# A change to a kernel

A Trainium2 kernel in raw Bass. Each change is traced through the code before it is run; then its result is given, and at the end why.

## The inputs

From the reference program:

~~~python
D_MODEL = 2048
BATCH = 1
SEQ = 256
DEPTH = 2
FFN_HIDDEN = ((8 * D_MODEL + 3 * 256 - 1) // (3 * 256)) * 256
SC_WIDTH = D_MODEL // 2
SC_KERNEL = 3
DN_HEADS = 8
DN_HEAD_DIM = 128
DN_WIDTH = DN_HEADS * DN_HEAD_DIM
DN_CONV = 4
DN_CHUNK = 64
HY_WIDTHS = [SC_WIDTH, SC_WIDTH, SC_WIDTH, 3 * DN_WIDTH, DN_WIDTH, DN_HEADS, DN_HEADS]
HY_COLS = sum(HY_WIDTHS)
NSA_HEADS = 16
NSA_KV_HEADS = 4
NSA_HEAD_DIM = 128
NSA_KV_WIDTH = NSA_KV_HEADS * NSA_HEAD_DIM
CMP_BLOCK = 32
CMP_STRIDE = 16
CMP_HIDDEN = 2 * NSA_HEAD_DIM
SEL_BLOCK = 64
N_SELECT = 16
WINDOW = 512
SEL_Q_BLOCK = 16
WIN_Q_BLOCK = 128
NSA_WIDTHS = [NSA_HEADS * NSA_HEAD_DIM] + [NSA_KV_WIDTH] * 6 + [3 * NSA_HEADS]
NSA_COLS = sum(NSA_WIDTHS)
ATTN_SCALE = NSA_HEAD_DIM ** -0.5
ROPE_THETA = 10000.0
LN_EPS = 1e-5
NORM_EPS = 1e-6
NEG_INF = -1e30
DEEPNORM_ALPHA = (2 * DEPTH) ** 0.25
DEEPNORM_BETA = (8 * DEPTH) ** -0.25
N_EVEN = (DEPTH + 1) // 2
N_ODD = DEPTH // 2
~~~

The reference program's inputs, by name, type and shape:

~~~text
x: float32 [1, 256, 2048]
positions: int32 [1, 256]
ln_mix_g: float32 [2, 2048]
ln_mix_b: float32 [2, 2048]
ln_ffn_g: float32 [2, 2048]
ln_ffn_b: float32 [2, 2048]
ffn_w_in: float32 [2, 2048, 11264]
ffn_w_out: float32 [2, 5632, 2048]
hy_w_in: float32 [1, 2048, 7184]
sc_conv_w: float32 [1, 3, 1024]
dn_conv_w: float32 [1, 4, 3072]
dn_a_log: float32 [1, 8]
dn_dt_bias: float32 [1, 8]
dn_norm_w: float32 [1, 128]
hy_w_out: float32 [1, 2048, 2048]
nsa_w_in: float32 [1, 2048, 5168]
cmp_pos_k: float32 [1, 32, 128]
cmp_w1_k: float32 [1, 4096, 256]
cmp_w2_k: float32 [1, 256, 128]
cmp_pos_v: float32 [1, 32, 128]
cmp_w1_v: float32 [1, 4096, 256]
cmp_w2_v: float32 [1, 256, 128]
nsa_w_out: float32 [1, 2048, 2048]
~~~

## The kernel

This version passes the check below. Parts that the changes do not touch are left out, as marked.

~~~python
from contextlib import ExitStack
import numpy as np
import concourse.bass as bass
from concourse import mybir
F32 = mybir.dt.float32
F32R = mybir.dt.float32r
I32 = mybir.dt.int32
ALU = mybir.AluOpType
ACT = mybir.ActivationFunctionType
AX = mybir.AxisListType
ds = bass.ds
P = 128
D = 2048
KT = D // P
SEQ = 256
NT = SEQ // P
# ... lines 17 to 19 left out
CH = 512
# ... lines 21 to 23 left out
NH, NG = 16, 4
# ... lines 25 to 27 left out
NCMP = SEQ // STRIDE - CMPB // STRIDE + 1
# ... lines 29 to 43 left out
def at(c, i=None, per=0):
    return c if i is None else i * per + c
class Plan:
    def __init__(self):
        self.slab, self.chunk = {}, {}
        s = c = 0
        for name, slabs, chunks in (
            ("qkv", 24, 6), ("ba", 1, 1), ("sc", 24, 6), ("z0", 4, 1), ("z1", 4, 1), ("out0", 16, 0),
            ("ffn0", 88, 22), ("fout0", FT, 0),
            ("vs", 4, 1), ("kc", 4, 1), ("vc", 4, 1), ("gates", 1, 1), ("w1k", 4, 1), ("kvk", 4, 1), ("w1v", 4, 1), ("kv", 8, 2),
            ("q", 16, 4), ("out1", 16, 0),
            ("ffn1", 88, 22), ("fout1", FT, 0),
        ):
            self.slab[name], self.chunk[name] = s, c
            s, c = s + slabs, c + chunks
def trunk(nc, x_in, positions, ln_mix_g, ln_mix_b, ln_ffn_g, ln_ffn_b, ffn_w_in, ffn_w_out,
# ... lines 60 to 63 left out
    S, C = plan.slab, plan.chunk
    ctx = ExitStack()
    with ctx:
        def sem(name):
            return ctx.enter_context(nc.semaphore(name))
        place = [16512]
        def sb(name, shape, dt=F32, offset=None):
            size = 4 * int(np.prod(shape[1:]))
            if offset is None:
                offset = place[0]
                place[0] += (size + 31) // 32 * 32
            return nc.alloc_sbuf_tensor_at(name, shape, dt, offset=offset)
        raw = sb("raw", [P, RAW_SLOTS, 2048])
        w_hi = sb("w_hi", [P, HL_SLOTS, 1024], F32R)
        w_lo = sb("w_lo", [P, HL_SLOTS, 1024], F32R)
# ... lines 79 to 84 stand in the diff
        a_hi = sb("a_hi", [P, 4, SEQ], F32R)
        a_lo = sb("a_lo", [P, 4, SEQ], F32R)
        big_at = place[0]
        big = sb("big", [P, 12288])
        yt_at = place[0]
        yt = sb("yt", [P, KT, SEQ])
        gb_at = place[0]
        gb = sb("gb", [P, 2, D])
        ident = sb("ident", [P, P])
        ones = sb("ones", [P, P])
        upper = sb("upper", [P, P])
        neg_lower = sb("neg_lower", [P, P])
        blk_mask = sb("blk_mask", [P, len(BLOCKS), P])
        on_blocks = sb("on_blocks", [P, 4, 2 * BASE])
        low_half = sb("low_half", [P, 6])
        pick_blocks = sb("pick_blocks", [P, NCG])
        pick_gates = sb("pick_gates", [P, 3 * NH])
        lnT = sb("lnT", [P, 2, KT])
        stats = sb("stats", [P, NT, 4, 6])
        mv = sb("mv", [P, NT, 2])
        rstd = sb("rstd", [P, NT])
        nmr = sb("nmr", [P, NT])
        eps_ln = sb("eps_ln", [P, 1])
        eps_nm = sb("eps_nm", [P, 1])
        half_pi = sb("half_pi", [P, 1])
        sm = sb("sm", [P, 16, 16])
        misc_w = sb("misc_w", [P, 136])
        used = 0
        def part(n, shape_str=None, **kw):
            nonlocal used
            v = big[:, used:used + n]
            used += n
            assert used <= 12288
            return v.rearrange(shape_str, **kw) if shape_str else v
        qkvT = part(24 * SEQ, "p (f t) -> p f t", f=24)
# ... lines 120 to 125 left out
        vT_flat = big[:, 16 * SEQ:24 * SEQ]
        gb_flat = gb[:, :, :].rearrange("p a n -> p (a n)")
        dn_more = sb("dn_more", [P, 3, 2048], offset=x_at)
        row_more = sb("row_more", [P, SEQ + P], offset=a_at)
        beta_feature, gc_row = row_more[P - 32:P, 0:SEQ], row_more[0:NT * DNH, SEQ:SEQ + P]
# ... lines 131 to 146 left out
        base_in = sb("base_in", [P, 16, 2 * BASE], offset=a_at + 4 * 512)
        base_out = base_flat[:, 1536:2048].rearrange("p (m c) -> p m c", m=16)
        conv_in = gb_flat[:, 0:2048].rearrange("p (a f t) -> p a f t", a=2, f=4)
        conv_out = gb_flat[:, 2048:3072].rearrange("p (f t) -> p f t", f=4)
        ba_out = yt[:, KT - 1, :]
        norm_sq, norm_q = (gb_flat[:, n:n + 512].rearrange("p (h d) -> p h d", h=4) for n in (3072, 3584))
        hT = big[:, 0:FT * SEQ].rearrange("p (f t) -> p f t", f=FT)
# ... lines 154 to 156 left out
        used = 0
        qT = part(NH * SEQ, "p (h t) -> p h t", h=NH)
        ksT = part(2 * NG * SEQ, "p (b h t) -> p b h t", b=2, h=NG)
        gates_out = ksT[:, 0, 0, :]
        vs = part(2 * NT * 512, "p (b t n) -> p b t n", b=2, t=NT)
        kcT = part(2 * NG * SEQ, "p (b h t) -> p b h t", b=2, h=NG)
# ... lines 163 to 181 left out
        sc_more = sb("sc_more", [P, 2048], offset=a_at)
        sc_buf = [[base[:, 1024 * n:1024 * n + 1024] for n in range(2)] for base in (gb_flat, sc_more)]
        pT_buf = [gb_flat[:, 2048 + 1024 * n:3072 + 1024 * n].rearrange("p (k m) -> p k m", k=2) for n in range(2)]
        kc_flat = kcT.rearrange("p b h t -> p (b h t)")
# ... lines 186 to 188 left out
        gates = sm[:, 8:14, :].rearrange("p a b -> p (a b)").rearrange("p (t n) -> p t n", t=NT)
        blk_at = (gb_at, big_at)
        blk = [sb(f"blk{b}", [P, CMPB, 2 * NCG], F32R, offset=blk_at[b]) for b in range(2)]
        SLOT = 4 * 2048
        spare_at = [big_at + SLOT * k for k in range(6)] + [a_at] + [at_ + SLOT * k for at_ in (yt_at, xt_at, xt_at + 2 * SLOT) for k in range(2)]
        spare_hi = [sb(f"spare_hi{k}", [P, 1024], F32R, offset=v) for k, v in enumerate(spare_at)]
        spare_lo = [sb(f"spare_lo{k}", [P, 1024], F32R, offset=v + SLOT // 2) for k, v in enumerate(spare_at)]
# ... lines 196 to 201 stand in the diff
        half_used = sem("half_used")
        a_hi_ready, a_lo_ready = sem("a_hi_ready"), sem("a_lo_ready")
        pair_free = [sem(f"pair_free{n}") for n in range(2)]
        sp_ready = [sem(f"sp_ready{n}") for n in range(4)]
        sp_free = [sem(f"sp_free{n}") for n in range(4)]
        x_in_sem, xt_in, small_in, nsa_in, w2_in = sem("x_in_sem"), [sem(f"xt_in{q}") for q in range(8)], sem("small_in"), sem("nsa_in"), sem("w2_in")
        gb_in, out_done = sem("gb_in"), sem("out_done")
        consts, pool_chain, x_scaled = sem("consts"), sem("pool_chain"), sem("x_scaled")
        dve, act_done = sem("dve"), sem("act_done")
        var_ready, std_ready, nmr_ready, x_normed = sem("var_ready"), sem("std_ready"), sem("nmr_ready"), sem("x_normed")
        xt_hi_ready, xt_lo_ready = sem("xt_hi_ready"), sem("xt_lo_ready")
        stage_free, silu_done = sem("stage_free"), sem("silu_done")
        hT_ready = sem("hT_ready")
        bank_whole, xT_ready, yt_by_act, yt_by_dve = sem("bank_whole"), sem("xT_ready"), sem("yt_by_act"), sem("yt_by_dve")
        ident_ready, out_ready = sem("ident_ready"), sem("out_ready")
        out_by_pool = sem("out_by_pool")
        base_in_ready = sem("base_in_ready")
        gc_row_ready, gc_out, gc_in, beta_out, beta_in = sem("gc_row_ready"), sem("gc_out"), sem("gc_in"), sem("beta_out"), sem("beta_in")
        for_act, for_pe, from_act, gb_free = sem("for_act"), sem("for_pe"), sem("from_act"), sem("gb_free")
        block = ctx.enter_context(nc.Block())
        def pair(c):
            return bank[2 * (c % 2)], bank[2 * (c % 2) + 1]
# ... lines 224 to 232 left out
        for t, hh in units:
            uses([("kk", t, hh), ("kq", t, hh)])
# ... lines 235 to 269 left out
        N_GATES = 3 * NH
# ... lines 271 to 277 left out
        def wait_sp(eng, name, i=None, per=0):
            eng.wait_ge(sp_ready[K[name] % 4], at(K[name] // 4 + 1, i, per // 4))
# ... lines 280 to 301 left out
        def weights_of(h):
            if h in spared:
                return spare_hi[spared[h]][:, :], spare_lo[spared[h]][:, :]
            return w_hi[:, h % HL_SLOTS, :], w_lo[:, h % HL_SLOTS, :]
# ... lines 306 to 349 left out
        def _(sp):
            def slab(s, src, view, i=None, per=0):
                if s >= RAW_SLOTS:
                    sp.wait_ge(w_lo_ready, at(2 * (s - RAW_SLOTS) + 2, i, 2 * per))
# ... lines 354 to 358 left out
            def small(name, w):
                lo = w.shape[-1] - P
                slab(S[name], w[:, lo:lo + P].rearrange("(k p) n -> p k n", p=P),
                     lambda v: v.rearrange("p (k n) -> p k n", k=KT))
            def chunk(s, w, col, i=None, per=0):
                for quad in range(4):
                    slab(s + quad, cols(w, quad, col), as_in, i, per)
# ... lines 366 to 378 left out
            for p in range(8):
                quad, hf = divmod(p, 2)
# ... lines 381 to 383 left out
                sp.dma_start(as_in(raw[:, quad, :])[:, 2 * hf:2 * hf + 2, :], cols(w, quad, slice(3 * SC, 3 * SC + CH))[:, 2 * hf:2 * hf + 2, :])\
                  .then_inc((slab_in if hf else first_in)[quad], 16)
# ... lines 386 to 430 left out
        def _(pool):
# ... lines 432 to 507 left out
            if stop != "l0":
# ... lines 509 to 518 left out
                pool.tensor_tensor(v, v, gb[:, 1, cols], ALU.add).then_inc(out_by_pool, 1)
# ... lines 520 to 528 left out
        def _(act):
            h_next = [0]
            def halves(count, i=None, per=0):
                for _ in range(count):
# ... lines 533 to 537 left out
                    elif h % 2 == 0:
                        act.wait_ge(slab_in[h // 2 % RAW_SLOTS], at(16 * (h // 2 // RAW_SLOTS + 1), i, 2 * per))
                    if before_in_slot[h] is not None:
                        act.wait_ge(half_used, at(before_in_slot[h] + 1, i, per))
                    if h in all_split:
                        act.wait_ge(a_lo_ready, all_split[h])
                    if h in gates_halves:
                        src = half_of(h).rearrange("p (k n) -> p k n", n=P)[:, :, P - N_GATES:]
                        act.activation(gates_of(h)[:, :, 0:N_GATES], src, ACT.Copy).then_inc(w_hi_ready, 1)
                    else:
                        act.activation(weights_of(h)[0], half_of(h), ACT.Copy).then_inc(w_hi_ready, 1)
# ... lines 549 to 553 left out
            def chunk_in(c, i=None, per=0):
                act.wait_ge(half_used, at(chunk_end[c], i, 16 * per))
                return pair(c)
            def early_split(name, kt):
# ... lines 558 to 561 left out
                act.activation(xt_hi[:, kt, :], outer_src(name)[:, kt, :], ACT.Copy).then_inc(a_hi_ready, 1)
# ... lines 563 to 569 left out
            def outer(name, n):
                src = outer_src(name)
                def split(kt, i=None):
                    act.wait_ge(half_used, at(2 * (S[name] + kt) - 6, i, 8))
                    col = kt if i is None else ds(i * 4 + kt, 1)
                    s_ = src[:, col, :]
                    act.activation(a_hi[:, kt % 4, :], s_, ACT.Copy).then_inc(a_hi_ready, 1)
                def quad(kt, i=None):
# ... lines 578 to 608 left out
            def turned_hi(n, t, q):
# ... lines 610 to 614 left out
                act.activation(xt_hi[:, kts, tok], yt[:, kts, tok], ACT.Copy).then_inc(xt_hi_ready, 1)
# ... lines 616 to 637 left out
            def ffn(layer):
                c0 = C[f"ffn{layer}"]
                def gate(c, n, i=None):
                    b = chunk_in(c, i, 2)
                    if n:
                        act.wait_ge(pair_free[(c - 1) % 2], at((c - 1) // 2 + 1, i, 2))
                    for t in range(NT):
                        ins = act.activation(sg[:, t, :], b[t][:, :], ACT.Silu)
                    ins.then_inc(pair_free[c % 2], 1)
# ... lines 647 to 660 left out
            def last_cols(name, n):
                return sp_bank(name)[:, 0:SEQ].rearrange("p (t m) -> p t m", t=NT)[:, :, P - n:]
            halves(1)
            for p in range(8):
                act.wait_ge(xt_in[p], 16)
                act.activation(xt_hi[:, 2 * p:2 * p + 2, :], yt[:, 2 * p:2 * p + 2, :], ACT.Copy).then_inc(xt_hi_ready, 1)
                if p < 7:
                    halves(1)
            def qkv_turn(k, i=None):
# ... lines 670 to 681 stand in the diff
            act.activation(ba_out, chunk_in(C["ba"])[0][:, 0:SEQ], ACT.Copy).then_inc(pair_free[C["ba"] % 2], 1)
            n_from = [0]
            def done(ins):
                n_from[0] += 1
                ins.then_inc(from_act, 1)
            def square(u):
                act.activation(norm_sq, qkvT[:, 2 * u:2 * u + 2, :].rearrange("p f (a t) -> p (f a) t", a=2),
# ... lines 689 to 697 left out
            for j in range(2):
                for n in range(3):
                    m = 3 * j + n
                    if m == 0:
                        halves(8)
                        wait_sp(act, ("ba",))
                        act.activation(sm[:, 0:NT, :], last_cols(("ba",), 2 * DNH), ACT.Copy).then_inc(sp_free[K[("ba",)] % 4], 1)
# ... lines 705 to 724 left out
                    if n == 0:
                        c = C["sc"] + 3 * j
                        b = chunk_in(c)
                        act.wait_ge(stage_free, 7 + j)
                        for a in range(2):
                            ins = act.activation(conv_in[:, j, 2 * a:2 * a + 2, :],
                                                 b[a][:, :].rearrange("p (f t) -> p f t", f=2), ACT.Copy)
                        ins.then_inc(pair_free[c % 2], 1)
# ... lines 733 to 739 left out
            def put(name, dst, n=512):
                wait_sp(act, name)
                act.activation(dst, sp_bank(name)[:, 0:n].rearrange("p (h d) -> p h d", h=4), ACT.Copy)\
                   .then_inc(sp_free[K[name] % 4], 1)
            def z_out(j):
                c = C["z0"] + j
                b = chunk_in(c)
                for t in range(NT):
                    ins = act.activation(z_tok[:, t, 4 * j:4 * j + 4, :], b[t][:, :].rearrange("p (h d) -> p h d", h=4), ACT.Silu)
                ins.then_inc(pair_free[c % 2], 1)
# ... lines 750 to 773 left out
            for n in range(len(BLOCKS)):
                for t, hh in units:
                    if n == len(BLOCKS) - 1:
                        name = ("g", t, n, hh)
                        wait_sp(act, name)
                        act.activation(tiles_of(t, hh)[5][H:, :, 0:H], in_halves(sp_bank(name))[H:], ACT.Copy)\
# ... lines 780 to 785 left out
                if n < len(BLOCKS) - 1:
                    halves(1)
                    for t, hh in units:
                        name, T = ("tT", t, n, hh), tiles_of(t, hh)[3]
                        if n == len(BLOCKS) - 2:
                            wait_sp(act, name)
                            act.activation(T[0:H, :, 0:H], in_halves(sp_bank(name))[0:H], ACT.Copy).then_inc(sp_free[K[name] % 4], 1)
# ... lines 793 to 826 left out
            late_halves("out0", KT)
# ... lines 828 to 832 left out
            def rotary_tables():
                act.wait_ge(for_act, 23)
                for r, n in ((slice(0, P), slice(0, 2)), (slice(0, NCG), slice(2, 3))):
# ... lines 836 to 839 left out
                    act.activation(sv[:, :, half_n:], angle[r, n, :], ACT.Sin)
                    done(act.activation(cv[:, :, half_n:], turns[r, n, :], ACT.Sin, bias=half_pi[r], scale=-1.0))
            def keep_values(n, c):
                b = chunk_in(c)
                for t in range(NT):
                    ins = act.activation(vs[:, n, t, :], b[t][:, :], ACT.Copy)
                ins.then_inc(pair_free[c % 2], 1)
# ... lines 847 to 856 stand in the diff
            halves(8)
            keys_or_values(1, C["vc"])
            halves(2)
            c = C["gates"]
            act.activation(gates_out[0:2 * N_GATES], chunk_in(c)[0][0:2 * N_GATES, 0:SEQ], ACT.Copy).then_inc(pair_free[c % 2], 1)
            halves(4)
            wait_sp(act, ("gates",))
# ... lines 864 to 869 left out
            def put_sums(c):
                act.activation(cmp_h[0:2 * NCG], chunk_in(c)[0][0:2 * NCG, 0:CMPH], ACT.Copy).then_inc(pair_free[c % 2], 1)
            def rope_stage(c, n_for):
                b = chunk_in(c)
                act.wait_ge(for_act, n_for)
                for t in range(NT):
                    ins = act.activation(rope_in[:, t, :], b[t][:, :], ACT.Copy)
                ins.then_inc(pair_free[c % 2], 1)
# ... lines 878 to 892 left out
            act.activation(vcmp[0:NCMP], sp_bank(name)[0:NCMP, :].rearrange("p (g d) -> p g d", g=NG), ACT.Copy)\
# ... lines 894 to 912 left out
            def compressed_T(g, t):
                name = ("cT", g, t)
                wait_sp(act, name)
                act.activation(pT_cmp[0:NCMP], sp_bank(name)[0:NCMP, :], ACT.Copy).then_inc(sp_free[K[name] % 4], 1)
            def branches_T(g, t):
                for b in range(2):
                    for k in range(t + 1):
                        name = ("pT", g, t, b, k)
                        wait_sp(act, name)
                        act.activation(pT_buf[b][:, k, :], sp_bank(name)[:, :], ACT.Copy).then_inc(sp_free[K[name] % 4], 1)
# ... lines 923 to 967 left out
            late_halves("out1", KT)
# ... lines 969 to 976 left out
        def _(dv):
            h_next = [0]
            n_own, n_pe, n_act = [0], [0], [0]
            def own(ins, i=None, per=0):
                n_own[0] += 1
                ins.then_inc(dve, 1)
                dv.wait_ge(dve, at(n_own[0], i, per))
# ... lines 984 to 994 left out
            def halves(count, i=None, per=0):
                for _ in range(count):
# ... lines 997 to 999 left out
                    hi, lo = weights_of(h)
                    src = half_of(h)
                    if h in gates_halves:
                        src = src.rearrange("p (k n) -> p k n", n=P)[:, :, P - N_GATES:]
                        hi, lo = (gates_of(h)[:, :, n * N_GATES:(n + 1) * N_GATES] for n in range(2))
                    dv.wait_ge(w_hi_ready, at(h + 1, i, per))
                    dv.tensor_tensor(lo, src, hi.bitcast(F32), ALU.subtract).then_inc(w_lo_ready, 1)
# ... lines 1007 to 1009 left out
                with dv.Fori(0, n) as i:
                    body(i)
                assert n_own[0] == o + per_own
                n_own[0] += (n - 1) * per_own
                h_next[0] += (n - 1) * per_halves
            def chunk_in(c, i=None, per=0):
                dv.wait_ge(half_used, at(chunk_end[c], i, 16 * per))
# ... lines 1017 to 1022 stand in the diff
                return ap.unsqueeze(2).to_broadcast([ap.shape[0], ap.shape[1], n])
            def early_split(name, kt):
                dv.wait_ge(a_hi_ready, A0[name] + kt + 1)
                dv.tensor_tensor(xt_lo[:, kt, :], outer_src(name)[:, kt, :], xt_hi[:, kt, :].bitcast(F32), ALU.subtract)\
                  .then_inc(a_lo_ready, 1)
            def late_halves(name, n):
                for kt in range(EARLY[name]):
# ... lines 1030 to 1034 left out
            def outer(name, n, between, turn):
                src = outer_src(name)
                def split(kt, i=None):
                    dv.wait_ge(a_hi_ready, at(A0[name] + kt + 1, i, 4))
                    col = kt if i is None else ds(i * 4 + kt, 1)
# ... lines 1040 to 1042 left out
                def quad(kt, i=None, turn=None):
                    for j in range(4):
                        if kt + j + 2 < n:
                            split(kt + j + 2, i)
                        for k in range(2 if kt + j < n - 2 or i is not None else 0):
# ... lines 1048 to 1054 left out
                quad(0, None, turn)
                loop_over(n // 4 - 3, 8, lambda i: quad(4, i))
                quad(n - 8)
                quad(n - 4)
            def moments(n, t, c):
                if 4 * t + c < 7:
                    dv.wait_ge(bank_whole, 7 * n + 4 * t + c + 1)
                else:
                    dv.wait_ge(half_used, 2 * (S[("out0", "fout0", "out1", "fout1")[n]] + (FT if n % 2 else KT)))
                v = x[:, t, c * CH:(c + 1) * CH]
                own(dv.scalar_tensor_tensor(v, v, ALPHA, acc_bank(n, t, c)[:, :], ALU.mult, ALU.add))
# ... lines 1066 to 1076 left out
            def turned_y(n, t, q):
# ... lines 1078 to 1080 left out
                for a in range(4):
                    kt = 4 * q + a
                    ins = dv.tensor_scalar(yt[:, kt, tok], src[:, a * P:(a + 1) * P], lnT[:, 0, kt:kt + 1], lnT[:, 1, kt:kt + 1],
                                           ALU.mult, ALU.add)
                ins.then_inc(yt_by_dve, 1)
            def turned_lo(n, t, q):
                kts, tok = feature(t, q)
                dv.wait_ge(xt_hi_ready, 8 + turn_no(n, t, q))
                dv.tensor_tensor(xt_lo[:, kts, tok], yt[:, kts, tok], xt_hi[:, kts, tok].bitcast(F32), ALU.subtract)\
                  .then_inc(xt_lo_ready, 1)
# ... lines 1091 to 1128 left out
            def result(t, cols):
                v = x[:, t, cols]
                own(dv.scalar_tensor_tensor(v, v, mv[:, t, 0:1], gb[:, 0, cols], ALU.subtract, ALU.mult))
                dv.scalar_tensor_tensor(v, v, rstd[:, t:t + 1], gb[:, 1, cols], ALU.mult, ALU.add).then_inc(out_ready, 1)
# ... lines 1133 to 1150 left out
            def ffn(layer):
                c0 = C[f"ffn{layer}"]
                def up(n):
                    c = c0 + 2 * n + 1
                    chunk_staged(c - 1)
                    b = chunk_in(c)
# ... lines 1157 to 1160 left out
                    ins.then_inc(pair_free[c % 2], 1)
                def turn(n, k):
                    if k == 0:
                        chunk_staged(c0 + 2 * n + 1)
                    a, c = divmod(k, 4)
                    tok, feat = slice(32 * a, 32 * a + 32), slice(32 * c, 32 * c + 32)
                    src = hid[tok, :, :].rearrange("p t (f n) -> p t f n", f=4)[:, :, :, feat]
                    dst = hT[feat, 4 * n:4 * n + 4, :].rearrange("p f (t m) -> p t f m", t=NT)[:, :, :, tok]
                    ins = dv.transpose(dst, src)
# ... lines 1170 to 1192 left out
            for p in range(8):
                v = slice(2 * p, 2 * p + 2)
                dv.wait_ge(xt_hi_ready, p + 1)
                dv.tensor_tensor(xt_lo[:, v, :], yt[:, v, :], xt_hi[:, v, :].bitcast(F32), ALU.subtract).then_inc(xt_lo_ready, 1)
# ... lines 1197 to 1199 left out
            own(dv.tensor_reduce(low_half[:, 4:5], low_half[:, 0:4], AX.X, ALU.add))
# ... lines 1201 to 1203 left out
            def conv(dst, src, w, taps, i=None, per=0, per_halves=0):
                for tap in range(taps):
                    for f in range(4):
                        wv = w(f, taps - 1 - tap)
                        if tap == 0:
                            ins = dv.tensor_scalar(dst[:, f, :], src[:, f, :], wv, None, ALU.mult)
                        else:
                            ins = dv.scalar_tensor_tensor(dst[:, f, tap:], src[:, f, 0:SEQ - tap], wv, dst[:, f, tap:],
                                                          ALU.mult, ALU.add)
                    if tap < taps - 1:
                        own(ins, i, per)
                    if tap == 1:
                        halves(1, i, per_halves)
                ins.then_inc(stage_free, 1)
            def qkv_turn(k, i=None):
# ... lines 1219 to 1225 stand in the diff
                    f0 = 8 * k + 4 * j
                    conv(qkvT[:, f0:f0 + 4, :] if i is None else qkvT[:, ds(i * 8 + f0, 4), :], conv_in[:, j, :, :], w, DNK, i, 6, 16)
            qkv_turn(0)
            loop_over(2, 16, lambda i: qkv_turn(1, i), per_own=6)
            halves(2)
            s_, abs_, g_ = sm[:, 15, :], sm[:, 8, :], sm[:, 3, :]
            gc_, ngc, egc, nbe, beta, kdec = sm[:, 4, :], sm[:, 5, :], sm[:, 6, :], sm[:, 7, :], sm[:, 2, :], sm[:, 14, 8:16]
# ... lines 1233 to 1246 left out
            for j in range(2):
# ... lines 1248 to 1253 left out
                chunk_staged(c)
                b = chunk_in(c + 1)
                for a in range(2):
                    v = conv_in[:, j, 2 * a:2 * a + 2, :].rearrange("p f t -> p (f t)")
                    ins = dv.tensor_tensor(v, v, b[a][:, :], ALU.mult)
                ins.then_inc(pair_free[(c + 1) % 2], 1)
                dv.wait_ge(pair_free[(c + 1) % 2], (c + 1) // 2 + 1)
                conv(conv_out, conv_in[:, j, :, :], lambda f, tap: misc_w[:, 96 + 3 * (4 * j + f) + tap:97 + 3 * (4 * j + f) + tap], SCK)
                if j == 0:
                    halves_and_units(2, 4)
                else:
                    wait_sp_read(dv, ("ba",))
                    own(dv.tensor_tensor(th(s_), sm[:, 0:2, 8:16], bc(misc_w[:, 128:136], NT), ALU.add))
# ... lines 1267 to 1269 left out
                    own(dv.scalar_tensor_tensor(s_, s_, 0.0, sm[:, 9, :], ALU.max, ALU.add))
# ... lines 1271 to 1283 left out
                b = chunk_in(c + 2)
# ... lines 1285 to 1287 left out
                ins.then_inc(pair_free[(c + 2) % 2], 1)
            dv.wait_ge(gc_in, 16)
            for t, hh in units:
                Dt = tiles_of(t, hh)[0]
                ins = dv.tensor_tensor(Dt, Dt, bc(neg_lower[:, :], 4), ALU.add)
# ... lines 1293 to 1310 left out
            for t, hh in units:
# ... lines 1312 to 1314 left out
                wait_sp(dv, ("kk", t, hh))
                sp_out(dv.tensor_tensor(AT, sp4(("kk", t, hh)), Dt, ALU.mult), ("kk", t, hh))
                wait_sp_read(dv, ("kk", t, hh))
# ... lines 1318 to 1415 left out
            for hh in range(2):
# ... lines 1417 to 1419 left out
                sp_out(dv.tensor_tensor(AT, AT, sp4(name), ALU.add), name)
# ... lines 1421 to 1429 left out
            late_halves("out0", KT)
# ... lines 1431 to 1441 left out
            rows = [(slice(0, P), slice(0, 2)), (slice(0, NCG), slice(2, 3))]
            for r, n in rows:
# ... lines 1444 to 1447 left out
                own(dv.tensor_scalar(tv, av, float(1 / (2 * np.pi)), ROUND, ALU.mult, ALU.add))
                own(dv.tensor_scalar(tv, tv, ROUND, None, ALU.subtract))
                for part_ in (TWO_PI_1, TWO_PI_2, TWO_PI_3):
                    own(dv.scalar_tensor_tensor(av, tv, -part_, av, ALU.mult, ALU.add))
# ... lines 1452 to 1458 left out
            def block_sum(b, hf):
                lo = slice(16 * hf, 16 * hf + 16)
                for g in range(NG):
                    src = kcT[:, b, g, 16 * hf:16 * hf + 16 * NCMP].rearrange("p (n l) -> p l n", l=16)
                    ins = dv.tensor_tensor(blk_sum[:, lo, g * NCMP:(g + 1) * NCMP], src, over(posT[:, b, lo], NCMP), ALU.add)
                own(ins)
            def block_hi(b):
                own(dv.tensor_copy(blk[b][:, :, 0:NCG], blk_sum))
# ... lines 1467 to 1473 stand in the diff
            block_hi(0)
            block_lo(0)
            halves(6)
            dv.wait_ge(from_act, 21)
            n_from[0] = 21
            hd = DH // 2
            for cv, sv in ((cosb, sinb), (cosc[0:NCG].unsqueeze(1), sinc[0:NCG].unsqueeze(1))):
# ... lines 1481 to 1487 stand in the diff
            block_hi(1)
            halves(1)
            block_lo(1)
            halves(4)
            dv.wait_ge(for_pe, FP[("blocks", 1)])
            name = ("kcmp",)
            wait_sp(dv, name)
            kb = sp_bank(name)
            rows_ = slice(0, NCG)
# ... lines 1497 to 1501 left out
            to_pe(dv.tensor_tensor(ra, ra, rb, ALU.add), ("keys",))
            halves(1)
            def rope(c):
                chunk_staged(c)
# ... lines 1506 to 1514 left out
                dv.tensor_tensor(rope_a, rope_a, rope_b, ALU.add).then_inc(for_pe, 1)
            def put_T(k, dst):
                for a in range(2):
                    dv.wait_ge(sp_ready[(k + a) % 4], (k + a) // 4 + 1)
                    dv.tensor_copy(dst(a), bank[4 + (k + a) % 4][:, :].rearrange("p (h t) -> p h t", h=2)).then_inc(sp_free[(k + a) % 4], 1)
# ... lines 1520 to 1534 left out
            def scores(g, t):
# ... lines 1536 to 1540 left out
                sp_out(dv.scalar_tensor_tensor(sc_cmp[t], v, SCALE, bc(neg_cmp[:, t, :], HPG), ALU.mult, ALU.add), name)
                wait_sp_read(dv, name)
                to_act(dv.tensor_reduce(nmax[:, 0:4], sc_cmp[t], AX.X, ALU.max, negate=True))
                for b in range(2):
                    v = sc_buf[t][b][:, 0:HPG * kn].rearrange("p (h n) -> p h n", h=HPG)
                    hp = HPG // (t + 1)
                    for k in range(t + 1):
                        name = ("s", g, t, b, k)
                        wait_sp(dv, name)
                        mask = neg_upper.rearrange("p a n -> p (a n)")[:, SEQ - kn:SEQ]
                        sp_out(dv.scalar_tensor_tensor(v[:, hp * k:hp * k + hp, :], sp_bank(name)[:, :].rearrange("p (h n) -> p h n", h=hp),
                                                       SCALE, bc(mask, hp), ALU.mult, ALU.add), name)
# ... lines 1553 to 1564 left out
            def branches(g, t):
# ... lines 1566 to 1568 left out
                for b, name in enumerate((("co", g, t), ("po", g, t, 0), ("po", g, t, 1))):
                    wait_sp(dv, name)
                    for h in range(HPG):
# ... lines 1572 to 1574 left out
                        else:
                            ins = dv.scalar_tensor_tensor(o_buf[:, h, :], sp4(name)[:, h, :], w, o_buf[:, h, :], ALU.mult, ALU.add)
# ... lines 1577 to 1624 left out
            late_halves("out1", KT)
# ... lines 1626 to 1629 left out
        def _(pe):
            n_pe = [0]
            def sp_use(name, i=None, per=0):
                k = K[name]
                if k >= 4:
                    pe.wait_ge(sp_free[k % 4], at(k // 4, i, per // 4))
                return bank[4 + k % 4]
            def sp_done(ins, name):
                ins.then_inc(sp_ready[K[name] % 4], 1)
            def handed(name):
                pe.wait_ge(for_pe, FP[name])
            def used(ins, h=None):
                ins.then_inc(half_used, 1)
            def passes(dst, l_hi, l_lo, r_hi, r_lo, start, stop, shared=False):
# ... lines 1644 to 1649 stand in the diff
                for kk in range(2):
                    kt = 4 * quad + 2 * hf + kk
                    cols = slice(kk * CH, (kk + 1) * CH)
                    hi, lo = (w[:, cols] for w in weights_of(h))
                    if by_token:
                        for t in range(NT):
                            v = slice(t * P, (t + 1) * P)
                            ins = passes(b[t][:, :], xt_hi[:, kt, v], xt_lo[:, kt, v], hi, lo, kt == 0, kt == KT - 1)
                    else:
                        for f in range(4):
                            v = slice(f * P, (f + 1) * P)
                            ins = passes(b[f // 2][:, f % 2 * SEQ:(f % 2 + 1) * SEQ], hi[:, v], lo[:, v],
                                         xt_hi[:, kt, :], xt_lo[:, kt, :], kt == 0 and f % 2 == 0, kt == KT - 1, True)
                used(ins)
            def slab_in_chunk(s, quad, b, by_token, i, per, m, after):
                for hf in range(2):
                    if m is not None:
                        pe.wait_ge(xt_lo_ready, 2 * quad + hf + 1)
                    half_in_chunk(s, quad, hf, b, by_token, i, per)
                    if 2 * quad + hf + 1 in (after or {}):
                        after[2 * quad + hf + 1]()
            def chunk(s, c, by_token, i=None, per=0, between=None, m=None, after=None):
                if c >= 2:
                    pe.wait_ge(pair_free[c % 2], at(c // 2, i, per // 2))
                b = pair(c)
                if between:
                    after = {2: between}
                for quad in range(4):
                    slab_in_chunk(s, quad, b, by_token, i, 4 * per, m, after)
            def small(s, c):
                if c >= 2:
                    pe.wait_ge(pair_free[c % 2], c // 2)
                b = pair(c)[0]
                for hf in range(2):
                    h = 2 * s + hf
                    pe.wait_ge(w_lo_ready, h + 1)
                    for kk in range(KT // 2):
                        kt = hf * (KT // 2) + kk
                        cols = slice(kk * P, (kk + 1) * P)
                        ins = passes(b[:, 0:SEQ], w_hi[:, h % HL_SLOTS, cols], w_lo[:, h % HL_SLOTS, cols],
                                     xt_hi[:, kt, :], xt_lo[:, kt, :], kt == 0, kt == KT - 1)
                    used(ins)
            def both_parts(b, n, stacked, m, r_hi, r_lo, start, stop):
                def hi():
                    return pe.matmul(b[0:2 * m, 0:n], stacked[:, 0:2 * m], r_hi, start=start, stop=stop)
                def lo():
                    return pe.matmul(b[0:m, 0:n], stacked[:, 0:m], r_lo, start=False, stop=False)
                if stop:
                    lo()
                    return hi()
                hi()
                return lo()
            def stacked_gates():
                c = C["gates"]
                pe.wait_ge(pair_free[c % 2], c // 2)
                b = pair(c)[0]
                for hf, h in enumerate(gates_halves):
                    pe.wait_ge(w_lo_ready, h + 1)
                    for kk in range(KT // 2):
                        kt, w = hf * (KT // 2) + kk, gates_of(h)[:, kk, :]
                        ins = both_parts(b, SEQ, w, N_GATES, xt_hi[:, kt, :], xt_lo[:, kt, :], kt == 0, kt == KT - 1)
                    used(ins)
            def gates_T():
                c, name = C["gates"], ("gates",)
                pe.wait_ge(pair_free[c % 2], c // 2 + 1)
# ... lines 1715 to 1720 left out
            def small_T(name, c, src):
                pe.wait_ge(pair_free[c % 2], c // 2 + 1)
# ... lines 1723 to 1726 left out
            def outer(name, n):
# ... lines 1728 to 1730 left out
                for hf, t in ((0, 0), (1, 0), (1, 1), (0, 1)):
                    h = 2 * S[name] + hf
                    pe.wait_ge(w_lo_ready, h + 1)
                    if hf == 0:
                        pe.wait_ge(pair_free[(c + t) % 2], (c + t - 2) // 2 + 1)
# ... lines 1736 to 1751 left out
            def outer_tile(name, norm, kt, tokens, i=None):
                pe.wait_ge(a_lo_ready, at(A0[name] + kt + 1, i, 4))
                hi, lo = act_tile(name, kt)
                for hf in range(2):
                    h = 2 * (S[name] + kt) + hf
                    pe.wait_ge(w_lo_ready, at(h + 1, i, 8))
                    for cc in range(2):
                        for t in tokens:
                            v = slice(t * P, (t + 1) * P)
                            w = [part_[:, cc * CH:(cc + 1) * CH] for part_ in weights_of(h)]
                            ins = passes(acc_bank(norm, t, 2 * hf + cc)[:, :], hi[:, v], lo[:, v], *w, False, False)
                    if tokens[-1] == NT - 1:
                        used(ins)
            def outer_tail(name, norm, n):
                h0 = 2 * (S[name] + n - 2)
                for t in range(NT):
                    v = slice(t * P, (t + 1) * P)
                    outer_tile(name, norm, n - TAIL, [t])
                    for c in range(4):
                        hf, cols = c // 2, slice(c % 2 * CH, (c % 2 + 1) * CH)
                        for k in range(2):
                            kt, h = n - 2 + k, h0 + 2 * k + hf
                            hi, lo = act_tile(name, kt)
                            pe.wait_ge(w_lo_ready, h + 1)
                            pe.wait_ge(a_lo_ready, A0[name] + kt + 1)
                            w = [part_[:, cols] for part_ in weights_of(h)]
                            ins = passes(acc_bank(norm, t, c)[:, :], hi[:, v], lo[:, v], *w, False, k == 1)
# ... lines 1779 to 1799 left out
            def head(n):
                s, b = S[HEAD[n]], pair(C[HEAD[n]])
                def tokens_of(t, quad):
                    pe.wait_ge(xt_lo_ready, 8 + turn_no(n, t, quad))
                    for hf in range(2):
                        h = 2 * (s + quad) + hf
                        pe.wait_ge(w_lo_ready, h + 1)
                        for kk in range(2):
                            kt, v = 4 * quad + 2 * hf + kk, slice(t * P, (t + 1) * P)
                            w = [part_[:, kk * CH:(kk + 1) * CH] for part_ in weights_of(h)]
                            ins = passes(b[t][:, :], xt_hi[:, kt, v], xt_lo[:, kt, v], *w, kt == 0, kt == KT - 1)
                        if t:
                            used(ins)
                        elif hf == 0 and quad >= 2:
                            x_tile_T(n, 1, 2 * quad - 4)
                            x_tile_T(n, 1, 2 * quad - 3)
                x_tile_T(n, 0, 3)
                for t in range(NT):
                    for quad in range(4):
                        tokens_of(t, quad)
            def ffn(layer):
                s0, c0 = S[f"ffn{layer}"], C[f"ffn{layer}"]
                head(2 * layer)
                chunk(s0 + 4, c0 + 1, True)
                with pe.Fori(0, 5) as i:
                    for n in range(2):
                        chunk(s0 + 8 + 8 * n, c0 + 2 + 2 * n, True, i, 4)
# ... lines 1827 to 1838 stand in the diff
                name = ("norm", u)
                b = sp_use(name)
                sp_done(pe.matmul(b[:, :], ones[:, :], norm_sq.rearrange("p h d -> p (h d)"), start=True, stop=True), name)
            def decays():
                handed(("g",))
                b = sp_use(("gc",))
                pe.matmul(b[:, 0:16], upper[:, :], sm[:, 3, :], start=True, stop=True)
                pe.matmul(b[0:NT * DNH, P:2 * P], sm[:, 3, :], upper[:, :], start=True, stop=True)
                sp_done(pe.matmul(b[:, 16:24], ones[:, :], sm[:, 3, 0:8], start=True, stop=True), ("gc",))
            for n in range(6):
# ... lines 1849 to 1854 left out
                chunk(S["sc"] + 4 * n, C["sc"] + n, False, after=after)
            pe.wait_ge(for_act, 8)
            pe.wait_ge(silu_done, 6)
            def transposes(name, srcs, rows=P):
                b = sp_use(name)
                for h, src in enumerate(srcs):
# ... lines 1861 to 1863 left out
            def z_halves(count):
                for _ in range(count):
                    j, m = divmod(n_z[0], 8)
                    c = C["z0"] + j
                    if m == 0:
                        pe.wait_ge(pair_free[c % 2], c // 2)
                    half_in_chunk(S["z0"] + 4 * j, m // 2, m % 2, pair(c), True)
# ... lines 1871 to 1890 left out
            for t, hh in units:
                v = slice(t * P, (t + 1) * P)
                by_head(("kk", t, hh), lambda h: qkvT[:, 8 + 4 * hh + h, v], lambda h: qkvT[:, 8 + 4 * hh + h, v])
# ... lines 1894 to 1938 left out
            def out_halves(count, norm=0, name="out0"):
                for _ in range(count):
# ... lines 1941 to 1943 left out
                    pe.wait_ge(w_lo_ready, h + 1)
                    on_small = name == "out0" and col == 1 and kt == 0
                    for t, cc in ((1, 0), (1, 1), (0, 0), (0, 1)) if on_small else ((0, 0), (1, 0), (0, 1), (1, 1)):
# ... lines 1947 to 1949 left out
                        w = [part_[:, cc * CH:(cc + 1) * CH] for part_ in weights_of(h)]
                        v = slice(t * P, (t + 1) * P)
                        ins = passes(acc_bank(norm, t, 2 * col + cc)[:, :], xt_hi[:, kt, v], xt_lo[:, kt, v], *w, kt == 0, False)
                    used(ins)
# ... lines 1954 to 1970 left out
            for c in (C["z0"], C["z1"]):
                pe.wait_ge(pair_free[c % 2], c // 2 + 1)
# ... lines 1973 to 1978 left out
            for hh in range(2):
                v = slice(P, 2 * P)
# ... lines 1981 to 1989 left out
            turned_out(0)
            out_halves(2)
            turned_out(1)
            assert [K[("y", t, hh)] % 4 for t in range(NT) for hh in range(2)] == [2, 3, 0, 1]
            out_halves(EARLY["out0"])
            late_outer("out0", KT, 0)
            ffn(0)
# ... lines 1997 to 2004 stand in the diff
                b = sp_use(name)
                for k in range(2):
                    ins = pe.matmul(b[:, 64 * k:64 * k + NCG], cmp_h[0:2 * NCG, k * P:(k + 1) * P], pick_blocks[0:2 * NCG, :],
                                    start=True, stop=True)
                sp_done(ins, name)
            def keys_cmp():
                name = ("kcmp",)
# ... lines 2012 to 2031 left out
            def compress(b_, after):
                s, c = (S["w1k"], C["w1k"]) if b_ == 0 else (S["w1v"], C["w1v"])
                pe.wait_ge(pair_free[c % 2], c // 2)
                b = pair(c)[0]
                handed(("blocks", b_))
                for q in range(8):
                    h = 2 * s + q
                    pe.wait_ge(w_lo_ready, h + 1)
                    for ll in range(4):
                        l = 4 * q + ll
                        cols = slice(ll * CMPH, (ll + 1) * CMPH)
                        ins = both_parts(b, CMPH, blk[b_][:, l, :], NCG, w_hi[:, h % HL_SLOTS, cols], w_lo[:, h % HL_SLOTS, cols],
                                         l == 0, l == CMPB - 1)
                    used(ins)
                    if q + 1 in after:
                        after[q + 1]()
            def heads_T(names):
                for a, name in enumerate(names):
                    b = sp_use(name)
                    for h in range(2):
                        for t in range(NT):
                            ins = pe.transpose(b[:, h * SEQ + t * P:h * SEQ + (t + 1) * P],
# ... lines 2054 to 2059 left out
            chunk(S["kvk"], C["kvk"], True, after={2: lambda: hidden_T(("kh",), C["w1k"]), 5: keys_cmp})
            compress(1, {3: keys_cmp_T})
            chunk(S["kv"], C["kv"], True, after={2: lambda: hidden_T(("vh",), C["w1v"]), 4: lambda: turned(0), 6: values_cmp})
            chunk(S["kv"] + 4, C["kv"] + 1, True, after={2: lambda: turned(1)})
            chunk(S["q"], C["q"], True)
            def scores(g, t):
                v = slice(t * P, (t + 1) * P)
# ... lines 2067 to 2116 left out
            def fill(count):
                for _ in range(count):
                    if n_q[0] < 8 * NG:
                        j, m = divmod(n_q[0], 8)
                        c = C["q"] + j
                        if m == 0:
                            pe.wait_ge(pair_free[c % 2], c // 2)
                        half_in_chunk(S["q"] + 4 * j, m // 2, m % 2, pair(c), True)
                        n_q[0] += 1
                    else:
                        if n_out[0] == 0:
                            for c in (C["q"] + NG - 2, C["q"] + NG - 1):
                                pe.wait_ge(pair_free[c % 2], c // 2 + 1)
# ... lines 2130 to 2196 left out
~~~

## The check

Each version is built for the chip and then run in the instruction-level simulator with its race detector on. The run must end, and the outputs must be finite and agree with the reference within bounds. A version can fail by a data race, a semaphore race, a deadlock, NaN or inf, wrong values, a read of memory that it has not written, or a refusal by the build. The simulator fills memory that was never written with NaN and refuses most reads of bytes that still belong to an earlier tile. The race detector takes semaphore waits and drains, with what follows from them, as order. Queue order serves between TensorE's matmuls and transposes, except in the row-tile case below; on another engine it does not order a compute instruction's write after an earlier compute instruction's read, whatever the distance. It also counts as data races, when nothing orders them, two engines on one PSUM bank and 32-partition quadrant, reads included; two matmuls from different row tiles of one tiling mode into one bank and quadrant; and two Pool instructions in which different Q7 cores both read or both write the same 16 partitions, the cores being counted from each operand's start partition. A wait on an engine's compute instruction covers its earlier compute instructions. Most reads of SBUF or PSUM bytes last written under another tensor's name are refused, padding included.

## Change 1, to the kernel above

~~~diff
--- before.py
+++ after.py
@@ -79,6 +79,7 @@
         xt_at = place[0]
         xt_hi = sb("xt_hi", [P, KT, SEQ], F32R)
         xt_lo = sb("xt_lo", [P, KT, SEQ], F32R)
+        xt_both = sb("xt_both", [P, 2, KT, SEQ], F32R, offset=xt_at)
         x_at = place[0]
         x = sb("x", [P, NT, D])
         a_at = place[0]
@@ -196,6 +197,9 @@
         bank = [ctx.enter_context(nc.psum_tensor(f"bank{n}", [P, 512], F32)) for n in range(8)]
         def pair(c):
             return bank[2 * (c % 2)], bank[2 * (c % 2) + 1]
+        def wide(c):
+            return *pair(c), bank[4 + 2 * (c % 2)], bank[5 + 2 * (c % 2)]
+        halves_staged = sem("halves_staged")
         slab_in = [sem(f"slab_in{n}") for n in range(RAW_SLOTS)]
         first_in = [sem(f"first_in{n}") for n in range(RAW_SLOTS)]
         w_hi_ready, w_lo_ready = sem("w_hi_ready"), sem("w_lo_ready")
@@ -670,12 +674,12 @@
                 for j in range(2):
                     halves(LEAD if k + j == 0 else 8, i, 16)
                     c = C["qkv"] + 2 * k + j
-                    b = chunk_in(c, i, 1)
+                    chunk_in(c, i, 1)
+                    b = wide(c)
                     act.wait_ge(stage_free, at(2 * k + j + 1, i, 2))
-                    for n in range(2):
-                        ins = act.activation(conv_in[:, j, 2 * n:2 * n + 2, :],
-                                             b[n][:, :].rearrange("p (f t) -> p f t", f=2), ACT.Copy)
-                    ins.then_inc(pair_free[c % 2], 1)
+                    for f in range(4):
+                        ins = act.activation(conv_in[:, j, f, :], b[f][:, 0:SEQ], ACT.Copy)
+                    ins.then_inc(halves_staged, 1)
             qkv_turn(0)
             loop_over(2, 16, lambda i: qkv_turn(1, i))
             halves(2)
@@ -847,10 +851,10 @@
             halves(3)
             keep_values(0, C["vs"])
             def keys_or_values(n, c):
-                b = chunk_in(c)
-                for a in range(2):
-                    ins = act.activation(kcT[:, n, 2 * a:2 * a + 2, :], b[a][:, :].rearrange("p (f t) -> p f t", f=2), ACT.Copy)
-                ins.then_inc(pair_free[c % 2], 1)
+                chunk_in(c)
+                for f, b in enumerate(wide(c)):
+                    ins = act.activation(kcT[:, n, f, :], b[:, 0:SEQ], ACT.Copy)
+                ins.then_inc(halves_staged, 1)
             halves(8)
             keys_or_values(0, C["kc"])
             rotary_tables()
@@ -1017,6 +1021,12 @@
                 return pair(c)
             def chunk_staged(c, i=None, per=0):
                 dv.wait_ge(pair_free[c % 2], at(c // 2 + 1, i, per))
+            def chunk_joined(c, n, dst, i=None, per=0):
+                dv.wait_ge(halves_staged, at(n, i, 2 * per))
+                for f, b in enumerate(wide(c)):
+                    ins = dv.tensor_tensor(dst(f), dst(f), b[:, SEQ:], ALU.add)
+                ins.then_inc(pair_free[c % 2], 1)
+                chunk_staged(c, i, per)
             def bc(ap, n):
                 return ap.unsqueeze(1).to_broadcast([ap.shape[0], n, ap.shape[-1]])
             def over(ap, n):
@@ -1219,7 +1229,7 @@
                 for j in range(2):
                     if k + j:
                         halves(7, i, 16)
-                    chunk_staged(C["qkv"] + 2 * k + j, i, 1)
+                    chunk_joined(C["qkv"] + 2 * k + j, 2 * k + j + 1, lambda f: conv_in[:, j, f, :], i, 1)
                     def w(f, tap):
                         n = 32 * k + 16 * j + 4 * f + tap
                         return misc_w[:, n:n + 1] if i is None else misc_w[:, ds(i * 32 + n, 1)]
@@ -1467,7 +1477,7 @@
             def block_lo(b):
                 to_pe(dv.tensor_tensor(blk[b][:, :, NCG:], blk_sum, blk[b][:, :, 0:NCG].bitcast(F32), ALU.subtract), ("blocks", b))
             dv.wait_ge(x_scaled, 2 * NT)
-            chunk_staged(C["kc"])
+            chunk_joined(C["kc"], 7, lambda f: kcT[:, 0, f, :])
             for hf in range(2):
                 block_sum(0, hf)
             halves(2)
@@ -1481,7 +1491,7 @@
                 own(dv.tensor_copy(cv[:, :, 0:hd], cv[:, :, hd:]))
                 own(dv.tensor_scalar(sv[:, :, 0:hd], sv[:, :, hd:], -1.0, None, ALU.mult))
             halves(9)
-            chunk_staged(C["vc"])
+            chunk_joined(C["vc"], 8, lambda f: kcT[:, 1, f, :])
             for hf in range(2):
                 block_sum(1, hf)
                 halves(2 - hf)
@@ -1644,6 +1654,25 @@
                 pe.matmul(dst, l_hi, r_hi, start=start, stop=False, skip_group_check=shared)
                 pe.matmul(dst, l_hi, r_lo, start=False, stop=False, skip_group_check=shared)
                 return pe.matmul(dst, l_lo, r_hi, start=False, stop=stop, skip_group_check=shared)
+            def half_in_wide(s, quad, hf, b, i=None, per=0):
+                h = 2 * (s + quad) + hf
+                pe.wait_ge(w_lo_ready, at(h + 1, i, 2 * per))
+                hi, lo = weights_of(h)
+                for kk in range(2):
+                    kt = 4 * quad + 2 * hf + kk
+                    for f in range(4):
+                        v = slice(kk * CH + f * P, kk * CH + (f + 1) * P)
+                        pe.matmul(b[f][:, :], hi[:, v], xt_both[:, :, kt, :], start=kt == 0, stop=False, skip_group_check=True)
+                        ins = pe.matmul(b[f][:, 0:SEQ], lo[:, v], xt_hi[:, kt, :], start=False, stop=kt == KT - 1, skip_group_check=True)
+                used(ins)
+            def wide_chunk(s, c, i=None, per=0, m=None):
+                if c >= 2:
+                    pe.wait_ge(pair_free[c % 2], at(c // 2, i, per // 2))
+                for quad in range(4):
+                    for hf in range(2):
+                        if m is not None:
+                            pe.wait_ge(xt_lo_ready, 2 * quad + hf + 1)
+                        half_in_wide(s, quad, hf, wide(c), i, 4 * per)
             def half_in_chunk(s, quad, hf, b, by_token, i=None, per=0):
                 h = 2 * (s + quad) + hf
                 pe.wait_ge(w_lo_ready, at(h + 1, i, 2 * per))
@@ -1827,12 +1856,12 @@
                         chunk(s0 + 12 + 8 * n, c0 + 3 + 2 * n, True, i, 4)
                 outer(f"fout{layer}", FT)
             chunks_before = {"out0": C["ffn0"], "fout0": C["vs"], "out1": C["ffn1"], "fout1": C["fout1"]}
-            chunk(S["qkv"], C["qkv"], False, m=0)
+            wide_chunk(S["qkv"], C["qkv"], m=0)
             pe.wait_ge(ident_ready, 1)
-            chunk(S["qkv"] + 4, C["qkv"] + 1, False)
+            wide_chunk(S["qkv"] + 4, C["qkv"] + 1)
             with pe.Fori(0, 2) as i:
                 for j in range(2):
-                    chunk(S["qkv"] + 8 + 4 * j, C["qkv"] + 2 + j, False, i, 2)
+                    wide_chunk(S["qkv"] + 8 + 4 * j, C["qkv"] + 2 + j, i, 2)
             small(S["ba"], C["ba"])
             def squares_sum(u):
                 pe.wait_ge(act_done, u + 1)
@@ -1997,8 +2026,8 @@
             if stop == "l0":
                 return
             head(1)
-            chunk(S["kc"], C["kc"], False)
-            chunk(S["vc"], C["vc"], False)
+            wide_chunk(S["kc"], C["kc"])
+            wide_chunk(S["vc"], C["vc"])
             stacked_gates()
             def hidden_T(name, c):
                 pe.wait_ge(pair_free[c % 2], c // 2 + 1)
~~~

### Trace

1. The hunks, in order.
   - SBUF: `xt_both`, `[P, 2, KT, SEQ]` F32R at `offset=xt_at`, over the bytes of `xt_hi` and `xt_lo`.
   - `wide(c)` gives four banks: 0, 1, 4, 5 for even c and 2, 3, 6, 7 for odd c. New semaphore `halves_staged`.
   - ACT `qkv_turn`: copies columns 0:256 of four banks into `conv_in`; increments `halves_staged` instead of `pair_free`.
   - ACT `keys_or_values`: the same into `kcT`.
   - DVE `chunk_joined`: adds columns 256:512, increments `pair_free`, waits on it.
   - DVE `qkv_turn`, kc and vc: `chunk_staged` becomes `chunk_joined`, with counts 1 to 6, then 7, 8.
   - PE `half_in_wide` and `wide_chunk`: a 512-column matmul on `xt_both` and a 256-column one on `xt_hi`.
   - PE calls: qkv, kc and vc use `wide_chunk`.

2. Is the layout of `xt_both` the intended one? `xt_hi` takes KT*SEQ*4 = 16*256*4 = 16384 bytes per partition, a multiple of 32, so `xt_lo` starts at xt_at + 16384. `xt_both[:, 0]` covers exactly `xt_hi`, and `xt_both[:, 1]` covers exactly `xt_lo`. `place[0]` does not advance, because an offset is given. The total is 32768 bytes, ending at `x_at`. Geometry and space close.

3. Who writes those bytes under the name `xt_both` before the first read? At the start ACT runs `act.activation(xt_hi[:, 2 * p:2 * p + 2, :], ...)` for p = 0..7, and DVE runs `dv.tensor_tensor(xt_lo[:, v, :], yt[:, v, :], xt_hi[:, v, :].bitcast(F32), ...)`. Both write under the old names. No printed changed line writes `xt_both`; the diff adds only its allocation and the read in `half_in_wide`.
   `sb` calls `nc.alloc_sbuf_tensor_at(name, shape, dt, offset=offset)`, so `xt_both` is a separately allocated tensor with its own name. It is not a view such as `qkvT`, which is a slice of `big`, nor a `bitcast` of the same tensor.
   The check refuses most reads of bytes last written under another tensor's name. The first trip is s = S["qkv"] = 0, quad 0, hf 0, kk 0, kt 0, f 0: `pe.matmul(b[f][:, :], hi[:, v], xt_both[:, :, kt, :], ...)`. It waits for `xt_lo_ready` >= 1, so both halves of kt 0 hold correct numbers, but their last writers are `xt_hi` and `xt_lo`. This read is refused on every schedule.

4. Do the other overlaid tensors show a different use of names? `spare_hi[k]` is written by ACT through `weights_of(h)[0]` and read through the same `weights_of(h)`. `blk[b]` is written in `block_hi` and `block_lo` as `blk[b]` and read as `blk[b_]`. These overlays are reuses over time, each written under its own name before its read. `xt_both` is different: it is a second name for live data. The finding of step 3 stands.

5. Is the matmul legal otherwise? The moving operand is `[128, 2, 256]`, 512 elements, with partitions in dim 0 stepping one row and the later step 16*256 = 4096 elements staying inside the tensor's row. The Trainium skill's TensorE page gives 128x512 as the moving maximum, and 512 fp32 columns fill one bank. The stationary operand is 128 columns of a 1024-wide half: v runs from 0:128 to 896:1024. Legal.

6. Does accumulation hold? At kt 0 the 512-column matmul has `start=True`, and each f has a bank to itself, so the skill's PSUM page's zero region (one bank by the quadrants written) touches no other f. The lo matmul follows with `start=False` and adds on columns 0:256. The sums are hi·xhi + lo·xhi on the left and hi·xlo on the right; their sum equals the three products of `passes`. The right half never sees `stop=True`. The PSUM page says `last_mm` has no observable effect on hardware; the group check is skipped. The arithmetic closes.

7. Are the counts of `halves_staged` right? ACT increments once per chunk: k=0, j=0,1 gives 1, 2. The loop has k=1 and i=0,1, with DVE waiting on at(2k+j+1, i, 2): 3, 4, then 5, 6. kc gives 7 and vc gives 8, matching the constants.

8. Is the DVE's add ordered with its neighbours? The ACT copies precede `halves_staged`, whose wait covers ACT's earlier copies too, so ACT's and DVE's bank reads are ordered. The final add increments `pair_free`, and DVE then waits `pair_free[c % 2]` >= c//2 + 1: chunk 0 wants 1, chunk 1 wants 1 on the other parity, chunk 5 wants 3. So `conv` does not read its source early. Each add takes one PSUM input and one SBUF input and writes fp32 SBUF. This closes.

9. Does PE overwrite a bank early? Chunk c, from c = 2 on, waits `pair_free[c % 2]` >= c//2, which now means joined: chunk 2 waits for 1, chunk 4 for 2. `small` for ba, c = 6, waits for 3, that is, chunk 4 joined; the sc chunk c = 7 waits for chunk 5. Order closes inside qkv.

10. Do banks 4 to 7 clash with the `sp_use` slots? For its bank `sp_use` waits only on `sp_free`, and for its banks `wide_chunk` waits only on `pair_free`. By the plan kc is c = 38 (banks 0, 1, 4, 5) and vc is c = 39 (2, 3, 6, 7). Before kc, `head(1)` waits for all `xt_lo_ready` counts, which follow the turned tiles. The gates chunk c = 40 waits for `pair_free[0]` >= 20, kc joined. `compress(0, ...)` with c = 41 waits for `pair_free[1]` >= 20, vc joined. Whether an `sp_use` comes between vc and that wait, and which bank it takes, rests on lines left out (the table K and the calls near line 2055). It stays open, but lies far later than step 3.

11. Can the later release make a cycle? DVE already waited for the same ACT copies at the same places, so its position is unchanged; PE now waits for DVE too. At kc, DVE needs `x_scaled` and `halves_staged` 7, both ahead of the gates. For vc, DVE first runs 2+6+9 halves, whose slots depend on HL_SLOTS, left out. This also stays open, and is later.

12. Weighing. The scheme of sums, counts and releases is sound where printed; steps 10 and 11 are possible faults late in the program. Step 3 is certain and comes first, at the first matmul of the first qkv chunk: `xt_both[:, :, kt, :]` reads bytes last written as `xt_hi` and `xt_lo`. The forecast is a refused read of memory that belongs to another tensor.

Verdict before the run: it reads memory that it has not written, or goes out of bounds (chance of passing: 6 in 100).

### Result

The version read memory that it had not written, or went out of bounds.

~~~text
RuntimeError: Attempt to read data for sbuf tensor xt_both_54 (id: 11) accessed memory that's potentially conflicting with
  - xt_hi_52 (line 75, 
~~~

## Trying a fix

Step 3 found it: `xt_both_54` reads bytes last written as `xt_hi_52`; the message is cut after "line 75,". Writers and reader need one allocation, with `xt_hi` and `xt_lo` as views. Step 11's open cycle at vc is also mended: its join must precede `halves(9)`.

~~~diff
--- before.py
+++ after.py
@@ -78,7 +78,6 @@
         w_lo = sb("w_lo", [P, HL_SLOTS, 1024], F32R)
         xt_at = place[0]
-        xt_hi = sb("xt_hi", [P, KT, SEQ], F32R)
-        xt_lo = sb("xt_lo", [P, KT, SEQ], F32R)
-        xt_both = sb("xt_both", [P, 2, KT, SEQ], F32R, offset=xt_at)
+        xt_both = sb("xt_both", [P, 2, KT, SEQ], F32R)
+        xt_hi, xt_lo = xt_both[:, 0, :, :], xt_both[:, 1, :, :]
         x_at = place[0]
         x = sb("x", [P, NT, D])
@@ -1491,6 +1490,6 @@
                 own(dv.tensor_copy(cv[:, :, 0:hd], cv[:, :, hd:]))
                 own(dv.tensor_scalar(sv[:, :, 0:hd], sv[:, :, hd:], -1.0, None, ALU.mult))
+            chunk_joined(C["vc"], 8, lambda f: kcT[:, 1, f, :])
             halves(9)
-            chunk_joined(C["vc"], 8, lambda f: kcT[:, 1, f, :])
             for hf in range(2):
                 block_sum(1, hf)
~~~

All accesses now name `xt_both`, with unchanged bytes and space. At vc, 2 + 6 + 9 halves before the join reach w1k halves whose slots likely need `compress(0, ...)`, which waits for `pair_free[1]` at 20, the join itself. Joining after 2 + 6 halves still covers vc's eight and breaks that cycle. Left-out uses of `xt_hi`, the ACT lead at vc and small-bank order remain risks; a pass is more likely than not. Chance of passing: 72 in 100.

The patched version passed the check.

The patched version passed in the simulator, and it was not run on a chip. The shared allocation cures the refused read and keeps the wide matmuls and `xt_both`; addresses and data stay as they were. The second hunk was not run alone, so the cycle at vc is not shown by a run. It gives up the place of `halves(9)` ahead of vc's join. The try guessed at left-out lines for the slots and said so.

## Why change 1 failed

The rule that decides the case is the check's: most reads of bytes last written under another tensor's name are refused, and this matmul's read is one of them. Before the change `xt_hi` and `xt_lo` were read under the names they were written under.

On this fault a chip would not be harmed, though that is not run: by the code the offsets coincide, and PE waits `xt_lo_ready`, which DVE raises after waiting on `xt_hi_ready`. The shared allocation satisfies the checker and mends no wrong value.

The trace in hindsight. Step 3 decided it, and the message bears it out. Step 4 separated this from overlays such as `blk`, which are written under their own name before the read. Recounted and confirmed: 16384 and 32768 bytes, columns up to 896:1024, `halves_staged` 1 to 8, and chunk numbers 38 to 41 with their waits for 20. Steps 10 and 11 named no fault but left doubts resting on left-out lines, and the failing run settles neither, because it stopped on the read. The patched version still puts the wide chunks in banks 4 to 7 and passed, which answers step 10 for that version in the simulator only. It also joins vc before `halves(9)`, the place that step 11 left open, so its pass does not show whether the failing version's order would have ended.

To carry over. When a change adds a second allocation at the offset of tensors that are still live, in order to read them as one operand, check under which name those bytes were last written. Under this checker most reads have to go through the tensor under whose name the bytes were last written; making the parts views of one allocation is one way to have that.
